# Transformer trunk with modulated feed-forward blocks and two attention mixers

A Trainium2 kernel in Tile, and a series of changes to it. Each change is traced through the code, then its result is given.

The kernel runs feed-forward blocks and two mixers over 384 tokens held in X, with weights streamed from HBM into a three-slot raw ring (modulation weights into a two-slot one). `stream` splits each weight block of a step with `split` set into a rounded hi part (ScalarE) and a remainder lo (VectorE, or a negated ScalarE copy plus an accumulating DMA), held, unless the step brings its own `buf`, in four slots per tag, and `mm3` adds three matmul products in PSUM. A lookahead in `stream` splits weights before the step that multiplies them, and a step's `post` drains its PSUM tiles afterwards. Semaphores and slot waits come from the framework's record of reads and writes; only inside `manual_schedule` is the order of ScalarE and TensorE fixed to the order of the code. mixer_a joins attention heads with a convolution branch whose layer norm is done by centre, scale and finish, and projects both through `woa`.

## The inputs

The reference program's inputs, by name, type and shape:

~~~text
x_prompt: float32 [1, 128, 1024]
x_sample: float32 [1, 256, 1024]
cache_mla_ckv: float32 [1, 1, 128, 256]
cache_mla_krope: float32 [1, 1, 128, 32]
cache_gqa_k: float32 [1, 1, 128, 4, 64]
cache_gqa_v: float32 [1, 1, 128, 4, 64]
c: float32 [1, 1024]
c_ctx: float32 [1024]
g_ff1: float32 [2, 1024]
w_ff1_in: float32 [2, 1024, 5632]
w_ff1_out: float32 [2, 2816, 1024]
g_mix: float32 [2, 1024]
g_ff2: float32 [2, 1024]
w_ff2_in: float32 [2, 1024, 5632]
w_ff2_out: float32 [2, 2816, 1024]
w_mod: float32 [2, 1024, 9216]
b_mod: float32 [2, 9216]
w_in_a: float32 [1, 1024, 1696]
g_q_lora: float32 [1, 384]
w_q_up: float32 [1, 384, 768]
g_kv_lora: float32 [1, 256]
w_kv_up: float32 [1, 256, 1024]
w_dw: float32 [1, 31, 512]
b_dw: float32 [1, 512]
g_conv_ln: float32 [1, 512]
b_conv_ln: float32 [1, 512]
w_out_a: float32 [1, 1024, 1024]
w_in_c: float32 [1, 1024, 1536]
g_q_head: float32 [1, 64]
g_k_head: float32 [1, 64]
w_out_c: float32 [1, 1024, 1024]
g_final: float32 [1024]
~~~

## The kernel

This version passes the check below. Parts that the changes do not touch are left out, as marked.

~~~python
from collections import deque
import concourse.bass as bass
import concourse.tile as tile
from concourse import mybir
F32 = mybir.dt.float32
F32R = mybir.dt.float32r
BF16 = mybir.dt.bfloat16
I32 = mybir.dt.int32
AF = mybir.ActivationFunctionType
ALU = mybir.AluOpType
AX = mybir.AxisListType
PSUM = bass.MemoryType.PSUM
P = 128
D = 1024
ND = D // P
DFF = 2816
NF = DFF // P
NH = NF // 2
T = 384
TL = 256
TC = T - TL
TB = T + 2
UN = 2048
HW = 448
EPS = 1e-6
SEG = ((0, TL, 0), (TL, T, 1))
NRAW, NRAWM = 3, 2
PB = (4, 2, 2)
LEAD = "m0 m1 u00 x0 m2 u10 m3 u20 x1 u01 m4 m5 m6 u11 x2 m7 x3 u21"
DVD = (5,)
WORK = ("e0 m0 c0 m1 k0 i00 g0 q1 l00 e1 k1 q0 g1 a0 e2 c1 h0 a1 m2 z1 h1 j0 e3 i10 j1 f00 k2 l10 c2 g2 m3 c3 a2 f10 "
        "i20 f01 h2 l20 f11 k3 i01 j2 g3 q3 f20 l01 q2 f02 a3 z2 h3 m4 z3 j3 f21 k4 m5 f12 g4 f22 m6 i11 f03 k6 q5 "
        "f13 a4 q4 a5 h4 l11 g6 f23 h5 j4 m7 q7 j5 q6 f04 a6 i21 z4 f14 h6 z5 l21 f05 k7 g7 j6 f24 z6 f15 a7 z7 h7 "
        "f25 j7 r f06 f16 f26 t f07 f17 f27")
F0 = 5
LATE = 400
ORD = (0, 1, 4, 5, 2, 6, 3)
BG1, BG2 = 9, 9
V_GF1, V_GMIX, V_GF2, V_GFIN, V_BMOD, V_C = 0, 16, 32, 48, 56, 200
V_GQL, V_GKVL, V_BDW, V_GLN, V_BLN, V_WDW, V_GQH, V_GKH = 216, 219, 221, 225, 229, 233, 357, 358
NV = 359
K_ID, K_ONE, K_HSEL, K_COL, K_GSUM = 0, 128, 256, 288, 289
NK = 291
SH1, SC1, G1, SHM, SCM, GM, SH2, SC2, G2 = range(9)
SWAP8 = [(i // 16) * 16 + (i % 16 + 8) % 16 for i in range(32)]
SWAP16 = [(i + 16) % 32 for i in range(32)]
def pair_col(i, k):
    return (k // 4 * 8 + i * 4 + k % 4) * P
class Step:
    def __init__(self, ap=None, cols=0, split=True, mm=None, post=None, ring="raw", add=False):
        self.ap, self.cols, self.split, self.mm, self.post, self.ring = ap, cols, split, mm, post, ring
        self.add = add
        self.raw = self.buf = None
        self.parts = []
    def w(self, c, n=P):
        for c0, c1, hi, lo in self.parts:
            if c0 <= c < c1:
                return hi[:, c - c0:c - c0 + n], lo[:, c - c0:c - c0 + n]
class Trunk:
    def __init__(self, nc, tc, a):
        self.nc, self.tc, self.a = nc, tc, a
        self.mods = {}
        self.sq = {}
        self.later = []
        self.mid = []
        self.bg = []
    def run(self):
        nc, tc, a = self.nc, self.tc, self.a
        with tc.tile_pool(name="const", bufs=1) as const, \
                tc.tile_pool(name="raw", bufs=NRAW) as rawp, \
                tc.tile_pool(name="split", bufs=4) as splitp, \
                tc.tile_pool(name="tmp", bufs=2) as tmp, \
                tc.tile_pool(name="pmm", bufs=PB[0], space=PSUM) as pmm, \
                tc.tile_pool(name="ptr", bufs=PB[1], space=PSUM) as ptr, \
                tc.tile_pool(name="pax", bufs=PB[2], space=PSUM) as pax:
# ... lines 76 to 78 left out
    def ps_mm(self):
        return self.pmm.tile([P, 512], F32, tag="mm", name="ps_mm")
    def ps_tr(self):
        return self.ptr.tile([P, 512], F32, tag="tr", name="ps_tr")
    def ps_ax(self):
        return self.pax.tile([P, 512], F32, tag="ax", name="ps_ax")
    def tb(self, tag, cols=T, bufs=None, dt=F32):
        return self.tmp.tile([P, cols], dt, tag=tag, name=tag, bufs=bufs)
    def setup(self):
        nc, a, const = self.nc, self.a, self.const
        c = lambda shape, name, dt=F32: const.tile(shape, dt, tag=name, name=name)
# ... lines 90 to 103 left out
    def pad(self, cols):
        self.nc.gpsimd.memset(self.const.tile([P, cols], F32, tag=f"pad{cols}", name="pad"), 0.0)
    def take_h(self, dt):
        return [self.const.tile([P, ND, HW], dt, tag=n, name=n) for n in ("Hh", "Hl")]
    def load_e(self):
        self.eb = self.ffnp.tile([P, 2, D], F32, tag="eb", name="eb")
        self.nc.sync.dma_start(out=self.eb, in_=self.a["cc"].unsqueeze(0).to_broadcast([P, 2, D]))
        self.nc.scalar.activation(self.eb, self.eb, AF.Silu)
    def v(self, off, n=1):
        return self.vec[:, off:off + n]
    def split_half(self, s, h):
        self.split_hi(s, h)
        self.split_lo(s, h)
    def split_hi(self, s, h):
        half = UN // 2 if s.cols in (UN, UN // 2) else (s.cols // P + 1) // 2 * P
        c0, c1 = ((0, half), (half, s.cols))[h]
        if c0 == c1:
            return
        if s.buf:
            hi, lo = (b[:, c0:c1] for b in s.buf)
        else:
            hi, lo = (self.splitp.tile([P, UN // 2], F32R, tag=t, name="w" + t)[:, :c1 - c0] for t in ("hi", "lo"))
        self.nc.scalar.copy(hi, s.raw[:, c0:c1])
        s.parts.append((c0, c1, hi, lo))
    def split_lo(self, s, h):
        if h == len(s.parts):
            return
        c0, c1, hi, lo = s.parts[h]
        raw = s.raw[:, c0:c1]
        if s.add:
            self.nc.scalar.activation(lo, raw, AF.Copy, scale=-1.0)
            self.nc.gpsimd.dma_start(out=lo.bitcast(F32), in_=raw, accum_op=ALU.add)
        else:
            self.nc.vector.tensor_tensor(out=lo, in0=raw, in1=hi.bitcast(F32), op=ALU.subtract)
    def stream(self, steps):
        depth = {"raw": NRAW, "rawm": NRAWM}
        rest = {r: deque(s for s in steps if s.ap is not None and s.ring == r and s.raw is None)
                for r in depth}
        out = {r: deque() for r in depth}
        def load():
            def one(s):
                if len(out[s.ring]) == depth[s.ring]:
                    return False
                pool = self.rawp if s.ring == "raw" else self.ffnp
                s.raw = pool.tile([P, UN], F32, tag=s.ring, name=s.ring, bufs=depth[s.ring])
                self.nc.sync.dma_start(out=s.raw[:, :s.cols], in_=s.ap)
                out[s.ring].append(s)
                return True
            for r in ("raw", "rawm"):
                if r == "rawm" and i + 4 < mod1:
# ... lines 154 to 156 left out
        i = 0
        mod1 = min([k for k, s in enumerate(steps) if s.ring == "rawm"], default=0)
        load()
        done_split = {id(s) for s in steps if s.parts}
        def split(s):
            for h in range(2):
                self.split_half(s, h)
            done_split.add(id(s))
        consumed = set()
        def retire():
            for q in out.values():
                while q and id(q[0]) in consumed:
                    q.popleft()
            load()
        prev = None
        for i, s in enumerate(steps):
            want = 0
            for x in steps[i:]:
                if x.ap is not None and x.split:
                    if id(x) not in done_split:
                        if x.raw is None:
                            break
                        split(x)
                        consumed.add(id(x))
                        retire()
                    want += 1
                    if want == 2:
                        break
            if prev is not None and prev.post:
                prev.post()
            if s.mm:
                s.mm(s)
            while self.mid:
                self.mid.pop(0)()
            if s.ap is not None and not s.split:
                consumed.add(id(s))
            retire()
# ... lines 194 to 196 left out
            prev = s
        if prev is not None and prev.post:
            prev.post()
        while self.later:
            due, self.later = self.later, []
            for f in due:
                f()
    def pop_mid(self):
        if self.mid:
            self.mid.pop(0)()
    def pop_bg(self, n):
        for _ in range(n):
            self.bg = [q for q in self.bg if q]
            if not self.bg:
                return
            q = self.bg.pop(0)
            q.popleft()()
            self.bg.insert(1, q)
    def mm3(self, out, hi, lo, rh, rl, start, stop):
        mm = self.nc.tensor.matmul
        mm(out, lhsT=lo, rhs=rh, start=start, stop=False)
        mm(out, lhsT=hi, rhs=rl, start=False, stop=False)
        mm(out, lhsT=hi, rhs=rh, start=False, stop=stop)
    def start(self, units):
        nc, tc = self.nc, self.tc
        m = self.const.tile([P, ND, 2, 2], F32, tag="mstart", name="mstart")
        for s, t in zip(units, ("Gh2", "Gl2", "Gh1")):
            s.raw = self.ffnp.tile([P, UN], F32, tag=t, name="first")
        units[2].buf = [self.ffnp.tile([P, UN], F32R, tag=t, name="w" + t) for t in ("Gh3", "Gl3")]
        self.epad = self.ffnp.tile([P, ND, 32], F32, tag="Gl1", name="epad")
# ... lines 227 to 231 left out
        self.eb = self.ffnp.tile([P, 2, D], F32, tag="eb", name="eb")
        def mod_room(d):
            if d in (1, 3, 6):
                return self.ffnp.tile([P, UN], F32, tag="rawm", name="rawm", bufs=NRAWM)
            return self.rawp.tile([P, UN], F32, tag="raw", name="raw", bufs=NRAW)
# ... lines 237 to 246 left out
        def quarter(q):
            c, h = q // 2, q % 2
            ps = bank["e", q] = self.ps_tr()
            for j in range(4):
                nc.tensor.matmul(ps[:, j * P:j * P + P], rhs=self.ident, start=True, stop=True,
                                 lhsT=self.epad[:, 4 * h + j, c:c + 1].to_broadcast([P, P]))
        def spread(q):
            c, h = q // 2, q % 2
            (nc.vector.tensor_copy if h else nc.scalar.copy)(self.eb[:, c, 512 * h:512 * h + 512], bank["e", q])
# ... lines 256 to 266 left out
        def keep(d):
            bank["g", d] = self.tb("g")[:, 0:256]
            nc.scalar.copy(bank["g", d], bank[d][:, 0:256])
# ... lines 270 to 291 left out
    def mod_ve_steps(self, l, v):
        nc = self.nc
        st = {}
        def unit(u):
            def go(s):
                if self.eb is None:
                    self.load_e()
                if u == 0:
                    st["m"] = self.const.tile([P, ND, 2], F32, tag=f"mod{l}_{v}", name=f"mod{l}_{v}")
# ... lines 301 to 303 left out
            return go
        def post():
            m = st["m"]
            o = V_BMOD + (l * 9 + v) * ND
            nc.vector.tensor_tensor(out=m, in0=m, in1=self.vec[:, o:o + ND].unsqueeze(2).to_broadcast([P, ND, 2]),
                                    op=ALU.add)
            self.mod_finish(l, v, m)
        return [Step(self.a["wmt"][l, v, u], UN, False, unit(u), post if u == 3 else None, "rawm") for u in range(4)]
    def rows(self, raw, out):
        for i in range(2):
            for c in range(2):
                junk = raw[:, i] if c else self.ffnp.tile([P, D], BF16, tag="junk", name="junk")
# ... lines 316 to 328 left out
    def make_h(self, d, sh, gm):
        self.make_hi(d, sh, gm)
        self.make_lo(d, sh, gm)
    def make_hi(self, d, sh, gm):
        nc = self.nc
        nc.scalar.copy(self.Hh[:, d, T:TB], sh)
        for s0, s1, c in SEG:
            nc.scalar.activation(self.Hh[:, d, s0:s1], self.X[:, d, s0:s1], AF.Copy, scale=gm[:, c:c + 1])
# ... lines 337 to 344 left out
    def square(self, d):
        self.square_of(d)
        self.square_add(d)
    def square_of(self, d):
        sq = self.sq[d] = self.ssq if d == 0 else self.tb("sa")
        self.nc.scalar.activation(sq, self.X[:, d, :], AF.Square)
    def square_add(self, d):
        if d:
            self.nc.vector.tensor_tensor(out=self.ssq, in0=self.ssq, in1=self.sq.pop(d), op=ALU.add)
    def sum_rsqrt(self):
        ps = self.ps_ax()
        self.token_sums(ps, self.ssq)
        self.r3 = self.tb("r3", 3)
        self.rsqrt(self.r3, ps[:, 0:3], 1.0 / D)
    def token_sums(self, ps, sq):
        for t in range(3):
            self.nc.tensor.matmul(ps[:, t:t + 1], lhsT=sq[:, t * P:t * P + P], rhs=self.one, start=True, stop=True)
    def sum_spread(self):
        self.spread(self.R, self.r3)
    def sum_r(self, wide):
# ... lines 365 to 370 left out
        self.rsqrt(self.R, ps[:, :T], 1.0, self.tb("t2"), self.tb("g"))
    def spread(self, out, r):
        ps = self.ps_ax()
        self.turn_rows(ps, r)
        if out is not None:
            self.nc.scalar.copy(out, ps[:, :T])
        return ps
    def turn_rows(self, ps, r):
        g = r.shape[1] // 3
        n = P // g
        for t in range(3):
            for i in range(g):
                col = r[:, g * t + i:g * t + i + 1].to_broadcast([P, n])
                if g == 1:
                    self.nc.tensor.transpose(ps[:, t * P:t * P + P], col, self.ident)
                else:
                    self.nc.tensor.matmul(ps[n * i:n * i + n, t * P:t * P + P], lhsT=col, rhs=self.ident,
                                          start=True, stop=True, tile_position=(0, n * i))
    def rsqrt(self, out, src, scale, v=None, w=None):
        ve = self.nc.vector
        if v is None:
            v, w = (self.tb(t, 24)[:, :src.shape[1]] for t in ("rsv", "rsw"))
        ve.tensor_scalar(out=v, in0=src, scalar1=scale, scalar2=EPS, op0=ALU.mult, op1=ALU.add)
        ve.tensor_scalar(out=out.bitcast(I32), in0=v.bitcast(I32), scalar1=-0.5, scalar2=float(0x5F3759DF),
                         op0=ALU.mult, op1=ALU.add)
        for _ in range(3):
            ve.tensor_tensor(out=w, in0=out, in1=out, op=ALU.mult)
            ve.scalar_tensor_tensor(out=w, in0=w, scalar=-0.5, in1=v, op0=ALU.mult, op1=ALU.mult)
            ve.scalar_tensor_tensor(out=out, in0=w, scalar=1.5, in1=out, op0=ALU.add, op1=ALU.mult)
    def resid(self, d, ps, gate, nxt):
        nc = self.nc
        for s0, s1, c in SEG:
            nc.vector.scalar_tensor_tensor(
                out=self.X[:, d, s0:s1], in0=ps[:, s0:s1], scalar=gate[:, d, c:c + 1],
                in1=self.X[:, d, s0:s1], op0=ALU.mult, op1=ALU.add)
        if nxt is not None:
            l, sh, sc = nxt
            self.make_h(d, self.mods[l, sh][:, d], self.mods[l, sc][:, d])
        self.square(d)
        if nxt is None:
            if d == 0:
                self.Xg = self.take_h(F32)[0]
            nc.scalar.activation(self.Xg[:, d, :T], self.X[:, d], AF.Copy, scale=self.v(V_GFIN + d))
        elif d == ND - 1:
            self.mid.append(lambda: self.sum_r((l, sh) != (0, SHM)))
    def ffn(self, l, which, fill_in, fill_out, nxt, first=False):
# ... lines 417 to 420 left out
        with self.tc.tile_pool(name=f"ffn{l}{which}", bufs=1, reuse_waits="tile") as fp:
            self.ffnp = fp
            self.eb = None
            G = {}
            def gated(f):
                i = (f + 2) // 6
                if i not in G:
                    G[i] = [fp.tile([P, 6 if i else 4, T], F32R, tag=f"{t}{i}", name=t) for t in ("Gh", "Gl")]
                return [g[:, f - max(0, 6 * i - 2)] for g in G[i]]
            def in_step(f):
                st = {}
                def upto(s, n):
# ... lines 433 to 441 left out
                    st["k"] = n
                def post():
                    pa, pb = st["p"]
                    ba = self.tb("ba", 2)
                    nc.vector.tensor_copy(ba, pa[:, T:TB])
                    ta = self.tb("ta")
                    nc.vector.tensor_tensor(out=ta, in0=pa[:, :T], in1=self.R, op=ALU.mult)
                    sa = self.tb("sa")
                    for s0, s1, c in SEG:
                        nc.scalar.activation(sa[:, s0:s1], ta[:, s0:s1], AF.Silu, bias=ba[:, c:c + 1])
                    bb = self.tb("bb", 2)
                    nc.vector.tensor_copy(bb, pb[:, T:TB])
                    t2 = self.tb("t2")
                    nc.vector.tensor_tensor(out=t2, in0=pb[:, :T], in1=self.R, op=ALU.mult)
                    g = self.tb("g")
                    for s0, s1, c in SEG:
                        nc.vector.scalar_tensor_tensor(
                            out=g[:, s0:s1], in0=t2[:, s0:s1], scalar=bb[:, c:c + 1], in1=sa[:, s0:s1],
                            op0=ALU.add, op1=ALU.mult)
                    self.split_to(*gated(f), g)
# ... lines 462 to 464 left out
            def out_step(d, h, st):
                def mm(s):
                    if h == 0:
                        st["p"] = self.ps_mm()
                    for k in range(NH):
                        f = h * NH + k
                        self.mm3(st["p"][:, :T], *s.w(k * P), *gated(f), f == 0, f == NF - 1)
                def post():
                    self.resid(d, st["p"], self.mods[gkey], nxt)
                return Step(wo[d, h], NH * P, True, mm, post if h else None)
# ... lines 475 to 497 left out
            self.stream(steps)
    def in_unit(self, ap, posts, get=None, before=None, after=None, add=False):
        st = {}
        def mm(s):
            if before:
                before()
            ps = [(get or self.ps_mm)() for _ in posts]
            st["p"] = ps
            for k in range(ND):
                for i, p in enumerate(ps):
                    self.mm3(p[:, :TB], *s.w(pair_col(i, k)), self.Hh[:, k, :TB], self.Hl[:, k, :TB],
                             k == 0, k == ND - 1)
                if k == 4:
                    self.pop_mid()
            if after:
                after()
        def post():
            for f, p in zip(posts, st["p"]):
                f(p)
        return Step(ap, UN, True, mm, post, add=add)
    def norm_in(self, ps, out):
        nc = self.nc
        b = self.tb("ba", 2)
        nc.vector.tensor_copy(b, ps[:, T:TB])
        t = self.tb("ta")
        nc.vector.tensor_tensor(out=t, in0=ps[:, :T], in1=self.R, op=ALU.mult)
        for s0, s1, c in SEG:
            nc.scalar.activation(out[:, s0:s1], t[:, s0:s1], AF.Identity, bias=b[:, c:c + 1])
    def split_to(self, hi, lo, src):
        self.nc.scalar.copy(hi, src)
        self.nc.vector.tensor_tensor(out=lo, in0=src, in1=hi.bitcast(F32), op=ALU.subtract)
    def rope(self, x, cos, sin, swap, out, tmp):
        nc = self.nc
        t = tmp.tile([P, TL], F32, tag="rp", name="rp", bufs=2)
        nc.vector.stream_shuffle(out=t, in_=x, mask=swap)
        nc.vector.tensor_tensor(out=t, in0=t, in1=sin, op=ALU.mult)
        nc.vector.tensor_tensor(out=out, in0=x, in1=cos, op=ALU.mult)
        nc.vector.tensor_tensor(out=out, in0=out, in1=t, op=ALU.add)
    def attention(self, heads, pairs, pool=None):
        nc = self.nc
        S = {}
        room = []
        copy = nc.vector.tensor_copy if pool else nc.scalar.copy
        def scratch(i, h):
            if pool:
                return pool.tile([P, 7 * P], F32, tag=("pr", "pt")[i], name="pr", bufs=(4, 2)[i])
# ... lines 544 to 546 left out
            return room[n // 3][:, n % 3 * 7 * P:(n % 3 + 1) * 7 * P]
        def scores(hs, part=None):
            if part is None:
                scores(hs, 0)
# ... lines 551 to 597 left out
        def values(hs, MXh, MXl, ps=None):
            q = (ps or self.ps_tr)()
            self.turn_rows(q, Rm.pop(hs[0]))
            R = self.tb("g")
# ... lines 602 to 614 left out
        groups = [list(range(i, i + 2)) for i in range(0, len(heads), 2)]
        def first():
            scores(groups[0])
            softmax(groups[0])
        def ahead(i):
            if i + 1 < len(groups):
                scores(groups[i + 1])
        def group(i, MXh, MXl, ps=None):
            turn(groups[i], ps)
            values(groups[i], MXh, MXl, ps)
            if i + 1 < len(groups):
                softmax(groups[i + 1])
            self.pop_bg(BG2)
        def rest(MXh, MXl, i0=0):
            for i in range(i0, len(groups)):
                ahead(i)
                group(i, MXh, MXl)
        def laid(MXh, MXl, i0, unit):
            with self.tc.manual_schedule(engines={mybir.EngineType.Activation, mybir.EngineType.PE}):
                for i in range(i0, len(groups)):
                    nxt = groups[i + 1:i + 2]
                    for hs in nxt:
                        scores(hs, 0)
                    turn(groups[i])
                    for hs in nxt:
                        scores(hs, 1)
                    if nxt:
                        softmax(groups[i + 1])
                    else:
                        self.split_half(unit, 0)
                        self.split_half(unit, 1)
                    values(groups[i], MXh, MXl)
        return first, rest, ahead, group, laid
    def out_steps(self, w, MXh, MXl, gate, nxt):
        steps = []
        def step(u):
            st = {}
            def mm(s):
                get = self.ps_tr if u == 2 else self.ps_mm
                st["p"] = [get(), get()]
                for k in range(ND):
                    for i, p in enumerate(st["p"]):
                        self.mm3(p[:, :T], *s.w(pair_col(i, k)), MXh[:, k], MXl[:, k], k == 0, k == ND - 1)
            def post():
                for i, p in enumerate(st["p"]):
                    self.resid(2 * u + i, p, gate(), nxt)
            return Step(w[u], UN, True, mm, post)
        return [step(u) for u in range(ND // 2)]
    def out_halves(self, w, MXh, MXl, gate, nxt):
        half = UN // 2
        sts = [{} for _ in range(3)]
        def step(u, h):
            st = sts[u]
            def mm(s):
                if h == 0:
                    get = self.ps_tr if u == 2 else self.ps_mm
                    st["p"] = [get(), get()]
                for k in range(4 * h, 4 * h + 4):
                    for i, p in enumerate(st["p"]):
                        self.mm3(p[:, :T], *s.w(pair_col(i, k) - h * half), MXh[:, k], MXl[:, k],
                                 k == 0, k == ND - 1)
            def post():
                for i, p in enumerate(st["p"]):
                    self.resid(2 * u + i, p, gate(), nxt)
            return Step(w[u][:, h * half:h * half + half], half, True, mm, post if h else None, add=True)
        last = self.out_steps(w, MXh, MXl, gate, nxt)[3]
        last.add = True
        return [step(u, 0) for u in range(3)], [step(u, 1) for u in range(3)], last
    def mixer_a(self, l, nxt):
        nc, a, tc = self.nc, self.a, self.tc
        with tc.tile_pool(name="ma", bufs=1, reuse_waits="tile") as mp:
            t1 = lambda shape, name, dt=F32: mp.tile(shape, dt, tag=name, name=name)
            qT = [t1([P, T], f"qT{h}") for h in range(8)]
            kT = [t1([P, 512], f"kT{h}") for h in range(8)]
            Vt = t1([P, 4, 512], "Vt")
            ub = [t1([P, 429], f"ub{j}") for j in range(4)]
            acc = [t1([P, 399], f"acc{j}") for j in range(4)]
            rs, nrs = t1([P, 3], "rs"), t1([P, 3], "nrs")
            with tc.tile_pool(name="map", bufs=1, reuse_waits="tile") as pp:
                t2 = lambda shape, name, dt=F32: pp.tile(shape, dt, tag=name, name=name)
                cqh, cql = t2([P, 3, T], "cqh", F32R), t2([P, 3, T], "cql", F32R)
                cat = t2([P, 2, 512], "cat")
                cath, catl = t2([P, 2, 512], "cath", F32R), t2([P, 2, 512], "catl", F32R)
                krf = t2([P, 512], "krf")
                rope = t2([P, 2, TL], "ropea")
                ropeq = t2([P, 2, T], "ropeaq")
                nc.scalar.dma_start(out=rope, in_=a["ropea"])
                nc.scalar.dma_start(out=ropeq, in_=a["ropeaq"])
                nc.scalar.dma_start(out=cat[:, :, 0:P], in_=a["cckv"])
                nc.scalar.dma_start(out=krf[:, 0:P], in_=a["ckr"])
                for j in range(4):
                    nc.gpsimd.memset(ub[j], 0.0)
                sqs = []
                def square(sums, src):
                    sq = pp.tile([P, T], F32, tag="sqq", name="sqq", bufs=4)
                    nc.scalar.activation(sq, src, AF.Square)
                    if sums:
                        nc.vector.tensor_tensor(out=sums[0], in0=sums[0], in1=sq, op=ALU.add)
                    else:
                        sums.append(sq)
                def p_cq(i):
                    def f(ps):
                        q = self.tb("t2")
                        self.norm_in(ps, q)
                        square(sqs, q)
                        g = self.v(V_GQL + i)
                        nc.scalar.activation(cqh[:, i], q, AF.Copy, scale=g)
                        nc.vector.scalar_tensor_tensor(out=cql[:, i], in0=q, scalar=g, in1=cqh[:, i].bitcast(F32),
                                                       op0=ALU.mult, op1=ALU.subtract)
                        if i == 2:
                            def sums():
                                p = self.ps_ax()
                                self.token_sums(p, sqs[0])
                                self.rsqrt(rs, p[:, 0:3], 1.0 / 384)
                                sc = float(96) ** -0.5
                                nc.vector.tensor_scalar(out=nrs, in0=rs, scalar1=-sc, scalar2=None, op0=ALU.mult)
                                nc.vector.tensor_scalar(out=rs, in0=rs, scalar1=sc, scalar2=None, op0=ALU.mult)
                            self.later.append(sums)
# ... lines 733 to 735 left out
                    def f(ps):
                        self.norm_in(ps, cat[:, i, P:512])
                        square(kvs, cat[:, i, P:512])
                        if i == 1:
                            self.later.append(ckv_norm)
                    return f
                def ckv_norm():
                    p = self.ps_ax()
                    self.token_sums(p, kvs[0])
                    rk = self.tb("sa")
                    r = self.tb("r3", 3)
                    self.rsqrt(r, p[:, 0:3], 1.0 / 256)
                    self.spread(rk, r)
                    for i in range(2):
                        nc.vector.scalar_tensor_tensor(out=cat[:, i, P:512], in0=cat[:, i, P:512],
                                                       scalar=self.v(V_GKVL + i), in1=rk, op0=ALU.mult, op1=ALU.mult)
                        nc.scalar.dma_start(out=a["o_ckv"][i], in_=cat[:, i, T:512])
                    self.split_to(cath, catl, cat)
                def p_kr(ps):
                    self.norm_in(ps, krf[:, P:512])
                    nc.scalar.dma_start(out=a["o_kr"], in_=krf[32:64, T:512])
                    self.rope(krf[:, P:T], rope[:, 0], rope[:, 1], SWAP8, krf[:, P:T], pp)
                    for h in range(8):
                        r = slice(64, P) if h % 2 == 0 else slice(0, 64)
                        nc.scalar.copy(kT[h][r, :], krf[r, :])
                def p_ua(j):
                    def f(ps):
                        b = self.tb("ba", 2)
                        nc.vector.tensor_copy(b, ps[:, T:TB])
                        t = self.tb("ta")
                        nc.vector.tensor_tensor(out=t, in0=ps[:, :T], in1=self.R, op=ALU.mult)
                        ua[j] = (t, b)
                    return f
                ua = {}
                def p_ub(j):
                    def f(ps):
                        b = self.tb("bb", 2)
                        nc.vector.tensor_copy(b, ps[:, T:TB])
                        t = self.tb("t2")
                        nc.vector.tensor_tensor(out=t, in0=ps[:, :T], in1=self.R, op=ALU.mult)
                        g = self.tb("sa")
                        for s0, s1, c in SEG:
                            nc.scalar.activation(g[:, s0:s1], t[:, s0:s1], AF.Sigmoid, bias=b[:, c:c + 1])
                        at, ab = ua[j]
                        for (s0, s1, c), o in zip(SEG, (15, 286)):
                            nc.vector.scalar_tensor_tensor(out=ub[j][:, o:o + s1 - s0], in0=at[:, s0:s1],
                                                           scalar=ab[:, c:c + 1], in1=g[:, s0:s1],
                                                           op0=ALU.add, op1=ALU.mult)
                        taps(j)
                    return f
                def taps(j):
                    w = lambda t: self.v(V_WDW + j * 31 + t)
                    src = lambda t: ub[j][:, t:t + 399]
                    def tap(t):
                        if t == 0:
                            nc.vector.tensor_scalar(out=acc[j], in0=src(t), scalar1=w(t), scalar2=self.v(V_BDW + j),
                                                    op0=ALU.mult, op1=ALU.add)
                        else:
# ... lines 794 to 796 left out
                def q_step(u):
                    def mm(s):
                        for h in range(4):
                            p = (self.ps_tr if u else self.ps_mm)()
                            for k in range(3):
                                self.mm3(p[:, :T], *s.w((3 * h + k) * P), cqh[:, k], cql[:, k], k == 0, k == 2)
                            nc.vector.tensor_tensor(out=qT[4 * u + h], in0=p[:, :T], in1=ropeq[:, h % 2], op=ALU.mult)
                    return Step(a["wqu"][u], 1536, True, mm, add=True)
                def kv_step():
                    st = {}
                    def mm(s):
                        for pr in range(4):
                            p = self.ps_mm()
                            for k in range(2):
                                self.mm3(p, *s.w(k * 1024 + pr * P), cath[:, k], catl[:, k], k == 0, k == 1)
                            nc.scalar.copy(kT[2 * pr][0:64, :], p[0:64, :])
                            nc.scalar.copy(kT[2 * pr + 1][64:P, :], p[64:P, :])
                        first()
                        for kt in range(4):
                            p = self.ps_tr()
                            c = slice(kt * P, kt * P + P)
                            for k in range(2):
                                self.mm3(p, cath[:, k, c], catl[:, k, c], *s.w(k * 1024 + 512, 512),
                                         k == 0, k == 1)
                            nc.scalar.copy(Vt[:, kt], p)
                    return Step(a["wkvu"], UN, True, mm, add=True)
                heads = []
                for h in range(8):
                    V = lambda kt, h=h: Vt[:, kt, 64 * h:64 * h + 64]
                    heads.append((qT[h], kT[h], slice(0, P), V, rs, nrs, h // 2, h % 2))
                first, rest, _, _, _ = self.attention(heads, False)
                w = a["wia"]
                def bg(s):
                    post = s.post
                    def f():
                        if post:
                            post()
                        self.pop_bg(BG1)
                    s.post = f
                    return s
                steps = [self.in_unit(w[j], [p_ua(j), p_ub(j)], add=True) for j in range(4)]
                steps += [self.in_unit(w[4], [p_ckv(0), p_ckv(1)], add=True),
                          self.in_unit(w[5], [p_kr, p_cq(0)], add=True),
                          self.in_unit(w[6], [p_cq(1), p_cq(2)], add=True)]
                steps = [steps[i] for i in ORD]
                steps += [q_step(0), kv_step(), q_step(1)]
                self.stream([bg(s) for s in steps])
            with tc.tile_pool(name="maa", bufs=1, reuse_waits="tile") as ap:
                MXh = ap.tile([P, 8, T], F32R, tag="MXh", name="MXh")
                MXl = ap.tile([P, 8, T], F32R, tag="MXl", name="MXl")
                rest(MXh, MXl)
                self.Hh, self.Hl = self.take_h(F32R)
                self.pop_bg(1000)
                ln = [Step(mm=lambda s, f=f: f()) for f in self.conv_ln(ub, acc, MXh, MXl)]
                first, second, last = self.out_halves(a["woa"], MXh, MXl, lambda: self.mods[l, GM], nxt)
                self.stream([x for p in zip(first, ln) for x in p] + second + [last])
    def conv_ln(self, ub, acc, MXh, MXl):
        nc = self.nc
        cols = ((0, TL), (271, 399))
        sq, st = [], {}
        def centre():
            p = self.ps_ax()
            for o, (c0, c1) in ((0, cols[0]), (TL, cols[1])):
                for j in range(4):
                    nc.tensor.matmul(p[:, o:o + c1 - c0], lhsT=self.ones, rhs=acc[j][:, c0:c1],
                                     start=(j == 0), stop=(j == 3))
            for j in range(4):
                for o, (c0, c1) in ((0, cols[0]), (TL, cols[1])):
                    nc.vector.scalar_tensor_tensor(out=acc[j][:, c0:c1], in0=p[:, o:o + c1 - c0], scalar=-2.0,
                                                   in1=acc[j][:, c0:c1], op0=ALU.mult, op1=ALU.add)
                s = ub[j][:, 0:399]
                nc.scalar.activation(s, acc[j], AF.Square)
                sq.append(s)
                if j % 2:
                    nc.vector.tensor_tensor(out=sq[j - 1], in0=sq[j - 1], in1=s, op=ALU.add)
        def scale():
            p = self.ps_ax()
            for t, c in enumerate((0, P, 271)):
                for j in (0, 2):
                    nc.tensor.matmul(p[:, t:t + 1], lhsT=sq[j][:, c:c + P], rhs=self.one, start=(j == 0), stop=(j == 2))
            r3 = st["r"] = self.tb("r3", 3)
            self.rsqrt(r3, p[:, 0:3], 1.0 / 512)
            nc.scalar.activation(self.tb("ba", 2), r3[:, 0:2], AF.Silu)
        def finish():
            r = self.spread(None, st["r"])
            for j in range(4):
                n = self.tb("ta")
                for o, (c0, c1) in ((0, cols[0]), (TL, cols[1])):
                    nc.vector.tensor_tensor(out=n[:, o:o + c1 - c0], in0=acc[j][:, c0:c1], in1=r[:, o:o + c1 - c0],
                                            op=ALU.mult)
                g = self.tb("g")
                nc.scalar.activation(g, n, AF.Silu, scale=self.v(V_GLN + j), bias=self.v(V_BLN + j))
                self.split_to(MXh[:, 4 + j], MXl[:, 4 + j], g)
        return centre, scale, finish
    def mixer_c(self, l, nxt):
        nc, a, tc = self.nc, self.a, self.tc
        with tc.tile_pool(name="mc", bufs=1, reuse_waits="tile") as mp:
            t1 = lambda shape, name, dt=F32: mp.tile(shape, dt, tag=name, name=name)
            MXh, MXl = t1([P, 8, T], "MXh", F32R), t1([P, 8, T], "MXl", F32R)
            qT = [t1([P, T], f"qT{h}") for h in range(8)]
            kT = [t1([P, 512], f"kT{h}") for h in range(2)]
            Vt = t1([P, 4, 256], "Vt")
            sc = [t1([P, 24], f"sc{i}") for i in range(2)]
# ... lines 900 to 905 left out
            for i in range(2):
                nc.scalar.dma_start(out=kT[i][:, 0:P], in_=a["cgk"][i])
            nc.scalar.dma_start(out=Vt[:, 0, :], in_=a["cgv"])
            nc.vector.stream_shuffle(out=gsw, in_=gq, mask=SWAP16)
# ... lines 910 to 912 left out
            def head_sums(sqs):
                p = self.ps_ax()
                for i, sq in enumerate(sqs):
                    for t in range(3):
                        nc.tensor.matmul(p[:, 6 * i + 2 * t:6 * i + 2 * t + 2], lhsT=sq[:, t * P:t * P + P],
                                         rhs=self.hsel, start=True, stop=True)
                r = mp.tile([P, 12], F32, tag="r12", name="r12", bufs=2)
                self.rsqrt(r, p[:, 0:12], 1.0 / 64)
                return r
            def head_sums4(sqs):
                p = self.ps_ax()
                for g, sq in enumerate(sqs):
                    nc.tensor.matmul(p[32 * g:32 * g + 32, :T], lhsT=self.cst[:, K_HSEL:K_HSEL + 32], rhs=sq,
# ... lines 926 to 931 left out
                r = mp.tile([P, 24], F32, tag="r24", name="r24", bufs=1)
# ... lines 933 to 936 left out
            def p_k(i):
                def f(ps):
                    kb = mp.tile([P, T], F32, tag="kb", name="kb", bufs=2)
                    self.norm_in(ps, kb)
                    sq = mp.tile([P, T], F32, tag="sqk", name="sqk", bufs=2)
                    nc.scalar.activation(sq, kb, AF.Square)
                    kq.append((kb, sq))
                    if i == 1:
                        self.later.append(norm)
                return f
            def norm():
                r = head_sums([sq for _, sq in kq])
                for i, (kb, _) in enumerate(kq):
                    rk = mp.tile([P, T], F32, tag="rk", name="rk", bufs=1)
# ... lines 951 to 955 left out
            def p_v(i):
                def f(ps):
                    vb = mp.tile([P, T], F32, tag="vb", name="vb", bufs=2)
                    self.norm_in(ps, vb)
                    nc.scalar.dma_start(out=a["o_gv"][i], in_=vb[:, TL:T])
                    def tr():
                        p = self.ps_tr()
                        for t in range(3):
                            nc.tensor.transpose(p[:, t * P:t * P + P], vb[:, t * P:t * P + P], self.ident)
                        nc.vector.tensor_copy(Vt[:, 1:4, i * P:i * P + P],
                                              p[:, 0:T].rearrange("p (a b) -> p a b", b=P))
                    self.later.append(tr)
                return f
            qq = []
            def p_q(i):
                def f(ps):
                    qb = mp.tile([P, T], F32, tag="qb", name="qb", bufs=2)
                    self.norm_in(ps, qb)
                    sq = mp.tile([P, T], F32, tag="sqq", name="sqq", bufs=4)
                    nc.scalar.activation(sq, qb, AF.Square)
                    self.rope(qb[:, :TL], ropeq[:, 0], ropeq[:, 1], SWAP16, qT[i][:, :TL], mp)
                    nc.scalar.activation(qT[i][:, TL:T], qb[:, TL:T], AF.Copy, scale=gq)
                    qq.append(sq)
                    if i % 4 == 3:
                        four = qq[-4:]
                        def sums():
                            r = head_sums4(four)
                            nc.vector.tensor_scalar(out=sc[i // 4], in0=r, scalar1=0.125, scalar2=None, op0=ALU.mult)
                            nc.vector.tensor_scalar(out=nsc[i // 4], in0=r, scalar1=-0.125, scalar2=None, op0=ALU.mult)
                        (self.mid if i == 3 else self.later).append(sums)
# ... lines 986 to 988 left out
            for i in range(8):
                for h in range(2):
                    kv = 2 * (i % 2) + h
                    V = lambda kt, kv=kv: Vt[:, kt, 64 * kv:64 * kv + 64]
# ... lines 993 to 1003 left out
            outs[0].raw = self.rawp.tile([P, UN], F32, tag="raw", name="raw", bufs=NRAW)
# ... lines 1005 to 1007 left out
    def body(self):
        nc, a = self.nc, self.a
        self.setup()
        W = lambda l, *vs: [s for v in vs for s in self.mod_ve_steps(l, v)]
# ... lines 1012 to 1019 left out
    def store(self):
# ... lines 1021 to 1028 left out
        for h in range(2):
            for t in range(3):
                y = self.splitp.tile([P, UN // 2], F32R, tag=("hi", "lo")[(h + t) % 2], name="y")[:, :512].bitcast(F32)
# ... lines 1032 to 1036 left out
_OUTS = {"y": (3, P, D), "o_ckv": (2, P, TC), "o_kr": (32, TC), "o_gk": (2, P, TC), "o_gv": (2, P, TC)}
def _rope_tables(np, dim, n=TL, width=64):
# ... lines 1039 to 1041 left out
    pos = (np.repeat(np.arange(n // width), width), np.tile(np.arange(width), n // width))
# ... lines 1043 to 1128 left out
def kernel(**inputs):
# ... lines 1130 to 1134 left out
    aps = {k: nc.dram_tensor(k, v.shape, F32, kind="ExternalInput").ap() for k, v in arrays.items()}
    for k, s in _OUTS.items():
        aps[k] = nc.dram_tensor(k, s, F32, kind="ExternalOutput").ap()
# ... lines 1138 to 1147 left out
~~~

## The check

Each version is built for the chip and then run in the instruction-level simulator with its race detector on. The run must end, and the outputs must be finite and agree with the reference within bounds. A version can fail by a data race (a PSUM bank conflict among them), a semaphore race, a deadlock, NaN or inf, wrong values, a read of memory that it has not written, or a refusal by the build. The simulator fills memory that was never written with NaN and refuses most reads of bytes that still belong to an earlier tile. Tile gives a tile its slot at its first write; tiles of one tag take their slots in the order in which the code first writes them, while other ready work may be reordered; a deadlock over slots is found when the kernel is built.

## Change 1, to the kernel above

~~~diff
--- before.py
+++ after.py
@@ -36,6 +36,7 @@
 LATE = 400
 ORD = (0, 1, 4, 5, 2, 6, 3)
 BG1, BG2 = 9, 9
+AHEAD = (4, 4, 4, 3, 2, 3, 2, 1, 2, 1)
 V_GF1, V_GMIX, V_GF2, V_GFIN, V_BMOD, V_C = 0, 16, 32, 48, 56, 200
 V_GQL, V_GKVL, V_BDW, V_GLN, V_BLN, V_WDW, V_GQH, V_GKH = 216, 219, 221, 225, 229, 233, 357, 358
 NV = 359
@@ -135,7 +136,7 @@
             self.nc.gpsimd.dma_start(out=lo.bitcast(F32), in_=raw, accum_op=ALU.add)
         else:
             self.nc.vector.tensor_tensor(out=lo, in0=raw, in1=hi.bitcast(F32), op=ALU.subtract)
-    def stream(self, steps):
+    def stream(self, steps, ahead=None):
         depth = {"raw": NRAW, "rawm": NRAWM}
         rest = {r: deque(s for s in steps if s.ap is not None and s.ring == r and s.raw is None)
                 for r in depth}
@@ -180,7 +181,7 @@
                         consumed.add(id(x))
                         retire()
                     want += 1
-                    if want == 2:
+                    if want == (ahead[i] if ahead else 2):
                         break
             if prev is not None and prev.post:
                 prev.post()
@@ -660,26 +661,28 @@
                     self.resid(2 * u + i, p, gate(), nxt)
             return Step(w[u], UN, True, mm, post)
         return [step(u) for u in range(ND // 2)]
-    def out_halves(self, w, MXh, MXl, gate, nxt):
+    def out_halves(self, w, MXh, MXl, gate, nxt, amid):
         half = UN // 2
-        sts = [{} for _ in range(3)]
+        sts = [{"p": {}} for _ in range(4)]
+        def part(u, h, tiles):
+            st = sts[u]
+            for k in range(4 * h, 4 * h + 4):
+                for i in tiles:
+                    if i not in st["p"]:
+                        st["p"][i] = ((self.ps_ax, self.ps_mm)[i] if u == 3 else self.ps_tr if u == 2 else self.ps_mm)()
+                    hi, lo = st[h].w(pair_col(i, k) - h * half)
+                    self.mm3(st["p"][i][:, :T], hi, lo, MXh[:, k], MXl[:, k], k == 0, k == ND - 1)
+                    amid.get((u, h, 2 * (k % 4) + i), lambda: None)()
         def step(u, h):
-            st = sts[u]
             def mm(s):
-                if h == 0:
-                    get = self.ps_tr if u == 2 else self.ps_mm
-                    st["p"] = [get(), get()]
-                for k in range(4 * h, 4 * h + 4):
-                    for i, p in enumerate(st["p"]):
-                        self.mm3(p[:, :T], *s.w(pair_col(i, k) - h * half), MXh[:, k], MXl[:, k],
-                                 k == 0, k == ND - 1)
+                part(u, h, (0,) if (u, h) == (3, 0) else (0, 1))
             def post():
-                for i, p in enumerate(st["p"]):
-                    self.resid(2 * u + i, p, gate(), nxt)
-            return Step(w[u][:, h * half:h * half + half], half, True, mm, post if h else None, add=True)
-        last = self.out_steps(w, MXh, MXl, gate, nxt)[3]
-        last.add = True
-        return [step(u, 0) for u in range(3)], [step(u, 1) for u in range(3)], last
+                for i in range(2):
+                    self.resid(2 * u + i, sts[u]["p"][i], gate(), nxt)
+            s = sts[u][h] = Step(w[u][:, h * half:h * half + half], half, True, mm, post if h else None, add=(u, h) != (3, 1))
+            return s
+        first, second = ([step(u, h) for u in range(4)] for h in range(2))
+        return first, second[:2] + [Step(mm=lambda s: part(3, 0, (1,)))] + second[2:]
     def mixer_a(self, l, nxt):
         nc, a, tc = self.nc, self.a, self.tc
         with tc.tile_pool(name="ma", bufs=1, reuse_waits="tile") as mp:
@@ -847,9 +850,11 @@
                 rest(MXh, MXl)
                 self.Hh, self.Hl = self.take_h(F32R)
                 self.pop_bg(1000)
-                ln = [Step(mm=lambda s, f=f: f()) for f in self.conv_ln(ub, acc, MXh, MXl)]
-                first, second, last = self.out_halves(a["woa"], MXh, MXl, lambda: self.mods[l, GM], nxt)
-                self.stream([x for p in zip(first, ln) for x in p] + second + [last])
+                centre, scale, spread, finish = self.conv_ln(ub, acc, MXh, MXl)
+                first, second = self.out_halves(a["woa"], MXh, MXl, lambda: self.mods[l, GM], nxt,
+                                                {(1, 0, 1): centre, (2, 0, 3): scale, (3, 0, 0): spread})
+                with tc.manual_schedule(engines={mybir.EngineType.Activation, mybir.EngineType.PE}):
+                    self.stream(first + [Step(mm=lambda s: finish())] + second, AHEAD)
     def conv_ln(self, ub, acc, MXh, MXl):
         nc = self.nc
         cols = ((0, TL), (271, 399))
@@ -869,16 +874,18 @@
                 sq.append(s)
                 if j % 2:
                     nc.vector.tensor_tensor(out=sq[j - 1], in0=sq[j - 1], in1=s, op=ALU.add)
+            nc.scalar.activation(self.tb("ba", 2), sq[3][:, 0:2], AF.Silu)
         def scale():
-            p = self.ps_ax()
+            p = st["p"] = self.ps_ax()
             for t, c in enumerate((0, P, 271)):
                 for j in (0, 2):
                     nc.tensor.matmul(p[:, t:t + 1], lhsT=sq[j][:, c:c + P], rhs=self.one, start=(j == 0), stop=(j == 2))
             r3 = st["r"] = self.tb("r3", 3)
             self.rsqrt(r3, p[:, 0:3], 1.0 / 512)
-            nc.scalar.activation(self.tb("ba", 2), r3[:, 0:2], AF.Silu)
+        def spread():
+            self.turn_rows(st["p"], st["r"])
         def finish():
-            r = self.spread(None, st["r"])
+            r = st["p"]
             for j in range(4):
                 n = self.tb("ta")
                 for o, (c0, c1) in ((0, cols[0]), (TL, cols[1])):
@@ -887,7 +894,7 @@
                 g = self.tb("g")
                 nc.scalar.activation(g, n, AF.Silu, scale=self.v(V_GLN + j), bias=self.v(V_BLN + j))
                 self.split_to(MXh[:, 4 + j], MXl[:, 4 + j], g)
-        return centre, scale, finish
+        return centre, scale, spread, finish
     def mixer_c(self, l, nxt):
         nc, a, tc = self.nc, self.a, self.tc
         with tc.tile_pool(name="mc", bufs=1, reuse_waits="tile") as mp:
~~~

The change splits the output projection into eight half steps, weaves centre, scale and spread between their matmuls, fixes ScalarE's and TensorE's order with manual_schedule, and sets split lookahead from AHEAD. Two things are to be checked: whether every splitp hi/lo slot is freed by matmuls that need no later ScalarE work, and whether the ps_ax tiles of centre, scale and unit 3 keep their values until read.

The ten steps are (0,0), (1,0), (2,0), (3,0), finish, (0,1), (1,1), unit 3's second tile, (2,1) and (3,1). A half step has 1,024 columns, so it takes one of four hi and one of four lo slots. `AHEAD` places four splits at i=0 and one each at i=1, 2, 5 and 8. The last four reuse the slots of (0,0), (1,0), (2,0) and (0,1), whose matmuls are all recorded earlier. centre's squares, which scale's matmuls inside (2,0) read, precede the sixth split on ScalarE; finish's copies, which (0,1) reads, precede the seventh. No slot wait points at later ScalarE work.

Tag `ax` has two slots of one bank each. scale's tile lives until finish, so unit 3's first matmul waits for centre's eight VectorE reads, which need only centre's matmuls. `turn_rows` reads r3, so it overwrites columns 0 to 2 after `rsqrt` has read them, and its three transposes fill columns 0 to 383, exactly what finish reads. Unit 3 accumulates in the other bank until its `post` reads it.

Verdict: it passes the check.

Result: the version passed the check.

## Change 2, on top of change 1

~~~diff
--- before.py
+++ after.py
@@ -36,7 +36,6 @@
 LATE = 400
 ORD = (0, 1, 4, 5, 2, 6, 3)
 BG1, BG2 = 9, 9
-AHEAD = (4, 4, 4, 3, 2, 3, 2, 1, 2, 1)
 V_GF1, V_GMIX, V_GF2, V_GFIN, V_BMOD, V_C = 0, 16, 32, 48, 56, 200
 V_GQL, V_GKVL, V_BDW, V_GLN, V_BLN, V_WDW, V_GQH, V_GKH = 216, 219, 221, 225, 229, 233, 357, 358
 NV = 359
@@ -136,7 +135,7 @@
             self.nc.gpsimd.dma_start(out=lo.bitcast(F32), in_=raw, accum_op=ALU.add)
         else:
             self.nc.vector.tensor_tensor(out=lo, in0=raw, in1=hi.bitcast(F32), op=ALU.subtract)
-    def stream(self, steps, ahead=None):
+    def stream(self, steps, ahead=2):
         depth = {"raw": NRAW, "rawm": NRAWM}
         rest = {r: deque(s for s in steps if s.ap is not None and s.ring == r and s.raw is None)
                 for r in depth}
@@ -181,7 +180,7 @@
                         consumed.add(id(x))
                         retire()
                     want += 1
-                    if want == (ahead[i] if ahead else 2):
+                    if want == ahead:
                         break
             if prev is not None and prev.post:
                 prev.post()
@@ -679,7 +678,7 @@
             def post():
                 for i in range(2):
                     self.resid(2 * u + i, sts[u]["p"][i], gate(), nxt)
-            s = sts[u][h] = Step(w[u][:, h * half:h * half + half], half, True, mm, post if h else None, add=(u, h) != (3, 1))
+            s = sts[u][h] = Step(w[u][:, h * half:h * half + half], half, True, mm, post if h else None, add=True)
             return s
         first, second = ([step(u, h) for u in range(4)] for h in range(2))
         return first, second[:2] + [Step(mm=lambda s: part(3, 0, (1,)))] + second[2:]
@@ -758,9 +757,10 @@
                     self.norm_in(ps, krf[:, P:512])
                     nc.scalar.dma_start(out=a["o_kr"], in_=krf[32:64, T:512])
                     self.rope(krf[:, P:T], rope[:, 0], rope[:, 1], SWAP8, krf[:, P:T], pp)
-                    for h in range(8):
-                        r = slice(64, P) if h % 2 == 0 else slice(0, 64)
-                        nc.scalar.copy(kT[h][r, :], krf[r, :])
+                    with tc.high_priority(offset=-LATE):
+                        for h in range(8):
+                            r = slice(64, P) if h % 2 == 0 else slice(0, 64)
+                            nc.scalar.copy(kT[h][r, :], krf[r, :])
                 def p_ua(j):
                     def f(ps):
                         b = self.tb("ba", 2)
@@ -854,7 +854,7 @@
                 first, second = self.out_halves(a["woa"], MXh, MXl, lambda: self.mods[l, GM], nxt,
                                                 {(1, 0, 1): centre, (2, 0, 3): scale, (3, 0, 0): spread})
                 with tc.manual_schedule(engines={mybir.EngineType.Activation, mybir.EngineType.PE}):
-                    self.stream(first + [Step(mm=lambda s: finish())] + second, AHEAD)
+                    self.stream(first + [Step(mm=lambda s: finish())] + second, 4)
     def conv_ln(self, ub, acc, MXh, MXl):
         nc = self.nc
         cols = ((0, TL), (271, 399))
~~~

The change replaces AHEAD with a constant lookahead of 4 for mixer_a's output stream, sets add=True on every half step, and lowers the priority of p_kr's kT copies. Two things are to be checked: whether each kT half is written from krf before scores reads it, and whether each hi/lo slot written ahead of finish is freed by matmuls that do not depend on finish.

`p_kr` copies rows 64 to 127 of krf into even heads and rows 0 to 63 into odd ones. `kv_step`, recorded later, fills the opposite halves and then calls `first()`. A lowered priority only alters the choice among ready instructions; the recorded write-to-read dependencies on kT stand, so every half lands before scores.

At i=0 the four first halves fill the four hi slots. (0,1) at i=1 takes the slot of (0,0), (1,1) at i=2 that of (1,0), (2,1) at i=3 that of (2,0). At i=4 the count reaches four only with (3,1), so its hi copy stands on ScalarE before finish. The slots then belong to (3,0), (0,1), (1,1) and (2,1).

The matmuls of (0,1) read `MXh[:, k]` for k from 4 to 7, which finish's `split_to` writes on ScalarE behind the waiting copy. (1,1), unit 3's second tile and (2,1) queue behind (0,1) on TensorE. VectorE fills two `ta` slots; the third waits for finish's first Silu, also behind that copy. Nothing can free a hi slot, so the build deadlocks.

Verdict: it deadlocks.

Result: the version deadlocked.

~~~text
DeadlockException: Deadlock detected!
Tile whi_4511 (needed by I-4513, InstTensorCopy from kernel.py::126) is waiting for a slot of tag 'hi' of pool 'split' (bufs=4); all of that tag's slots are held by whi_4347, whi_4380, whi_4438, whi_4490.
Tile ta_4530 (needed by I-4531, InstTensorTensor from kernel.py::892) is waiting for a slot of tag 'ta' (without tag= or offset=, a tile's tag is its name) of pool 'tmp' (bufs=2); all of that tag's slots are held by ta_4516, ta_4523.
Tile raw_4749 (needed by I-4750, InstDMACopy from kernel.py::149) is waiting for a slot of tag 'raw' (without tag= or offset=, a tile's tag is its name) of pool 'raw' (bufs=3); all of that tag's slots are held by raw_4385, raw_4745, raw_4747.
If the tiles on a line above must be live at the same time, raise bufs= for their tag or give some of them another tag.
[cut]
~~~

## Change 3, on top of change 1

~~~diff
--- before.py
+++ after.py
@@ -181,7 +181,7 @@
                         consumed.add(id(x))
                         retire()
                     want += 1
-                    if want == (ahead[i] if ahead else 2):
+                    if want == ahead:
                         break
             if prev is not None and prev.post:
                 prev.post()
@@ -758,9 +758,10 @@
                     self.norm_in(ps, krf[:, P:512])
                     nc.scalar.dma_start(out=a["o_kr"], in_=krf[32:64, T:512])
                     self.rope(krf[:, P:T], rope[:, 0], rope[:, 1], SWAP8, krf[:, P:T], pp)
-                    for h in range(8):
-                        r = slice(64, P) if h % 2 == 0 else slice(0, 64)
-                        nc.scalar.copy(kT[h][r, :], krf[r, :])
+                    with tc.high_priority(offset=-LATE):
+                        for h in range(8):
+                            r = slice(64, P) if h % 2 == 0 else slice(0, 64)
+                            nc.scalar.copy(kT[h][r, :], krf[r, :])
                 def p_ua(j):
                     def f(ps):
                         b = self.tb("ba", 2)
~~~

The change makes stream compare want with ahead itself, and places p_kr's kT copies under tc.high_priority(offset=-LATE). Two things are to be checked: whether `want == ahead` ends the lookahead where splitp's four slots and the fixed ScalarE and TensorE order allow, and whether the kT copies read krf before its memory is reused and land before scores reads kT.

`AHEAD` is a tuple, the default `ahead` is None and `want` is an int, so `want == ahead` is never true. At i=0 of mixer_a's output stream the lookahead runs through all eight half steps, since `retire()` after each split lets the raw ring load the next. Under `manual_schedule` ScalarE thus has eight hi copies ahead of any work of centre.

The first four fill the hi slots. The matmuls of (0,0) free one for (0,1). Those of (1,0) pass centre's matmuls, which read `acc` and `ones`, and free one for (1,1). Now (2,0), (3,0), (0,1) and (1,1) hold the slots and (2,1) waits. On TensorE, (2,0) reaches `(2, 0, 3): scale` after its fourth `mm3`; scale's matmuls read `sq`, written by centre's squares, which stand behind the waiting copy. The rest of (2,0) stands behind scale, so its slot is never freed and the build deadlocks.

The kT copies keep their recorded dependencies: krf stays until they have read it, and `first()` is recorded after them.

Verdict: it deadlocks.

Result: the version deadlocked.

~~~text
DeadlockException: Deadlock detected!
Tile whi_4366 (needed by I-4368, InstTensorCopy from kernel.py::127) is waiting for a slot of tag 'hi' of pool 'split' (bufs=4); all of that tag's slots are held by whi_4340, whi_4347, whi_4354, whi_4361.
Tile raw_4746 (needed by I-4747, InstDMACopy from kernel.py::150) is waiting for a slot of tag 'raw' (without tag= or offset=, a tile's tag is its name) of pool 'raw' (bufs=3); all of that tag's slots are held by raw_4352, raw_4359, raw_4744.
If the tiles on a line above must be live at the same time, raise bufs= for their tag or give some of them another tag.
  line 1146, in kernel: with tile.TileContext(nc) as tc:
~~~

## Change 4, on top of change 1

~~~diff
--- before.py
+++ after.py
@@ -679,7 +679,7 @@
             def post():
                 for i in range(2):
                     self.resid(2 * u + i, sts[u]["p"][i], gate(), nxt)
-            s = sts[u][h] = Step(w[u][:, h * half:h * half + half], half, True, mm, post if h else None, add=(u, h) != (3, 1))
+            s = sts[u][h] = Step(w[u][:, h * half:h * half + half], half, True, mm, post if h else None, add=True)
             return s
         first, second = ([step(u, h) for u in range(4)] for h in range(2))
         return first, second[:2] + [Step(mm=lambda s: part(3, 0, (1,)))] + second[2:]
@@ -758,9 +758,10 @@
                     self.norm_in(ps, krf[:, P:512])
                     nc.scalar.dma_start(out=a["o_kr"], in_=krf[32:64, T:512])
                     self.rope(krf[:, P:T], rope[:, 0], rope[:, 1], SWAP8, krf[:, P:T], pp)
-                    for h in range(8):
-                        r = slice(64, P) if h % 2 == 0 else slice(0, 64)
-                        nc.scalar.copy(kT[h][r, :], krf[r, :])
+                    with tc.high_priority(offset=-LATE):
+                        for h in range(8):
+                            r = slice(64, P) if h % 2 == 0 else slice(0, 64)
+                            nc.scalar.copy(kT[h][r, :], krf[r, :])
                 def p_ua(j):
                     def f(ps):
                         b = self.tb("ba", 2)
~~~

The change forms the last half step's lo by a negated ScalarE copy and an accumulating DMA, and lowers the priority of p_kr's kT copies. Two things are to be checked: whether that half's hi and lo writes on ScalarE wait only for matmuls needing no later ScalarE work, and whether the kT copies read krf before its memory is reused and land before scores reads kT.

`AHEAD` puts four splits at i=0 and one each at i=1, 2, 5 and 8; the last is (3,1). By i=8 the matmuls of (0,1), (1,1) and unit 3's second tile are recorded, at i=5, 6 and 7, and of the seven earlier halves only (2,1) is still to be multiplied. The hi and lo of (3,1) take slots whose last readers are those matmuls. Those of (0,1) and (1,1) read `MXh[:, 4]` to `MXh[:, 7]`, which finish wrote on ScalarE at i=4. Unit 3's second tile reads `MXh[:, 0]` to `MXh[:, 3]` and takes a `mm` slot that VectorE's reads in unit 0's `post`, recorded at i=6, free. So neither ScalarE write waits for later ScalarE work. The negated copy leaves -hi in lo, and the DMA adds raw, giving raw minus hi; the matmuls at i=9 wait for it.

`norm_in`, the DMA of `ckr` and `rope` fill krf before the eight copies in recorded order. krf has one tile in pool `map`, whose bytes are released only after every recorded reader. `first()` is recorded in `kv_step`, after these copies and the copies of the opposite halves. `offset=-LATE` changes the choice among ready instructions and removes no dependency.

Verdict: it passes the check.

Result: the version passed the check.

## Change 5, to the kernel above

~~~diff
--- before.py
+++ after.py
@@ -36,6 +36,7 @@
 LATE = 400
 ORD = (0, 1, 4, 5, 2, 6, 3)
 BG1, BG2 = 9, 9
+AHEAD = (4, 4, 4, 3, 2, 3, 2, 1, 2, 1)
 V_GF1, V_GMIX, V_GF2, V_GFIN, V_BMOD, V_C = 0, 16, 32, 48, 56, 200
 V_GQL, V_GKVL, V_BDW, V_GLN, V_BLN, V_WDW, V_GQH, V_GKH = 216, 219, 221, 225, 229, 233, 357, 358
 NV = 359
@@ -135,7 +136,7 @@
             self.nc.gpsimd.dma_start(out=lo.bitcast(F32), in_=raw, accum_op=ALU.add)
         else:
             self.nc.vector.tensor_tensor(out=lo, in0=raw, in1=hi.bitcast(F32), op=ALU.subtract)
-    def stream(self, steps):
+    def stream(self, steps, ahead=None):
         depth = {"raw": NRAW, "rawm": NRAWM}
         rest = {r: deque(s for s in steps if s.ap is not None and s.ring == r and s.raw is None)
                 for r in depth}
@@ -180,7 +181,7 @@
                         consumed.add(id(x))
                         retire()
                     want += 1
-                    if want == 2:
+                    if want == (ahead[i] if ahead else 2):
                         break
             if prev is not None and prev.post:
                 prev.post()
@@ -755,9 +756,10 @@
                     self.norm_in(ps, krf[:, P:512])
                     nc.scalar.dma_start(out=a["o_kr"], in_=krf[32:64, T:512])
                     self.rope(krf[:, P:T], rope[:, 0], rope[:, 1], SWAP8, krf[:, P:T], pp)
-                    for h in range(8):
-                        r = slice(64, P) if h % 2 == 0 else slice(0, 64)
-                        nc.scalar.copy(kT[h][r, :], krf[r, :])
+                    with tc.high_priority(offset=-LATE):
+                        for h in range(8):
+                            r = slice(64, P) if h % 2 == 0 else slice(0, 64)
+                            nc.scalar.copy(kT[h][r, :], krf[r, :])
                 def p_ua(j):
                     def f(ps):
                         b = self.tb("ba", 2)
@@ -869,16 +871,18 @@
                 sq.append(s)
                 if j % 2:
                     nc.vector.tensor_tensor(out=sq[j - 1], in0=sq[j - 1], in1=s, op=ALU.add)
+            nc.scalar.activation(self.tb("ba", 2), sq[3][:, 0:2], AF.Silu)
         def scale():
-            p = self.ps_ax()
+            p = st["p"] = self.ps_ax()
             for t, c in enumerate((0, P, 271)):
                 for j in (0, 2):
                     nc.tensor.matmul(p[:, t:t + 1], lhsT=sq[j][:, c:c + P], rhs=self.one, start=(j == 0), stop=(j == 2))
             r3 = st["r"] = self.tb("r3", 3)
             self.rsqrt(r3, p[:, 0:3], 1.0 / 512)
-            nc.scalar.activation(self.tb("ba", 2), r3[:, 0:2], AF.Silu)
+        def spread():
+            self.turn_rows(st["p"], st["r"])
         def finish():
-            r = self.spread(None, st["r"])
+            r = st["p"]
             for j in range(4):
                 n = self.tb("ta")
                 for o, (c0, c1) in ((0, cols[0]), (TL, cols[1])):
~~~

The change adds AHEAD and an optional ahead argument to stream, lowers the priority of p_kr's kT copies, moves the small Silu into centre, and has finish read st["p"], with turn_rows placed in a new function spread. Two things are to be checked: whether each kT half is written before scores reads it, and whether every column of st["p"] that finish reads has been written by turn_rows.

`p_kr` is the post of `w[5]`, fourth in `ORD`; it copies rows 64 to 127 of krf into even heads and rows 0 to 63 into odd ones. `kv_step`, recorded later, writes the opposite rows and then calls `first()`. The lower priority leaves these write-to-read dependencies in place, so scores sees both halves of each kT.

scale stores its `ps_ax()` tile in `st["p"]` and writes `p[:, t:t + 1]` for t from 0 to 2: three columns. `spread` is local to `conv_ln`, whose return is still `return centre, scale, finish`; neither scale nor finish calls it, and mixer_a turns just those three into steps. `turn_rows` therefore never fills the tile. finish reads `r[:, o:o + c1 - c0]` with o=0, width 256, and o=256, width 128: columns 0 to 383.

Columns 3 to 383 have no write from this tile. Tag `ax` has two slots, used by earlier tiles, so those bytes still belong to one of them and the simulator refuses the read. On a chip, finish would multiply `acc` by stale values.

Verdict: it reads memory that it has not written, or goes out of bounds.

Result: the version read memory that it had not written, or went out of bounds.

~~~text
RuntimeError: Attempt to read data for psum tensor ps_ax_4429 (id: 146) accessed memory that's potentially conflicting with
  - ps_ax_4296 (line 85, 
~~~
